# A change to a kernel

A Trainium2 kernel in Tile. Each change is traced through the code before it is run; then its result is given, and at the end why.

## The inputs

From the reference program:

~~~python
D_MODEL = 1024
BATCH = 1
SEQ = 512
DEPTH = 2
CHUNK = 64
N_MIXERS = 2
N_MAMBA = (DEPTH + 1) // 2
N_RWKV = DEPTH // 2
N_VRES = max(N_RWKV - 1, 0)
D_FF = 2816
FFN_HALF = 0.5
NORM_EPS = 1e-6
N_NORMS = 6
M_EXPAND = 2
M_D_INNER = M_EXPAND * D_MODEL
M_HEADDIM = 64
M_HEADS = M_D_INNER // M_HEADDIM
M_GROUPS = 8
M_HPG = M_HEADS // M_GROUPS
M_D_STATE = 128
M_D_CONV = 4
M_CONV_DIM = M_D_INNER + 2 * M_GROUPS * M_D_STATE
M_D_IN_PROJ = M_D_INNER + M_CONV_DIM + M_HEADS
M_DT_MIN = 0.001
M_DT_MAX = 0.1
M_NORM_EPS = 1e-5
R_HEAD = 64
R_HEADS = D_MODEL // R_HEAD
R_DECAY_LORA = 64
R_AAA_LORA = 64
R_MV_LORA = 32
R_GATE_LORA = 128
R_N_SHIFT = 6
R_LNX_EPS = 64e-5
R_L2_EPS = 1e-12
kernel_name = "hybrid_mamba2_rwkv7_macaron_sandwich"
_first_inputs = setup_inputs
_narrow_inputs = setup_inputs
~~~

The reference program's inputs, by name, type and shape:

~~~text
x: float32 [1, 512, 1024]
norms: float32 [2, 6, 1024]
ffn_w_in: float32 [2, 2, 1024, 5632]
ffn_w_out: float32 [2, 2, 2816, 1024]
m_in_proj: float32 [1, 1024, 6176]
m_conv_w: float32 [1, 4, 4096]
m_conv_b: float32 [1, 4096]
m_dt_bias: float32 [1, 32]
m_A_log: float32 [1, 32]
m_D: float32 [1, 32]
m_norm_w: float32 [1, 2048]
m_out_proj: float32 [1, 2048, 1024]
r_mix: float32 [1, 6, 1024]
r_w_rkv: float32 [1, 3, 1024, 1024]
r_w_o: float32 [1, 1024, 1024]
r_w0: float32 [1, 1024]
r_w1: float32 [1, 1024, 64]
r_w2: float32 [1, 64, 1024]
r_a0: float32 [1, 1024]
r_a1: float32 [1, 1024, 64]
r_a2: float32 [1, 64, 1024]
r_v0: float32 [0, 1024]
r_v1: float32 [0, 1024, 32]
r_v2: float32 [0, 32, 1024]
r_g1: float32 [1, 1024, 128]
r_g2: float32 [1, 128, 1024]
r_k_k: float32 [1, 1024]
r_k_a: float32 [1, 1024]
r_r_k: float32 [1, 16, 64]
r_lnx_w: float32 [1, 1024]
r_lnx_b: float32 [1, 1024]
~~~

## The kernel

This version passes the check below. Parts that the changes do not touch are left out, as marked.

~~~python
# ... lines 1 to 4 stand in the diff
import concourse.tile as tile
from concourse import mybir
from concourse.bass_utils import run_bass_kernel_spmd
F32 = mybir.dt.float32
F32R = mybir.dt.float32r
I32 = mybir.dt.int32
AF = mybir.ActivationFunctionType
ALU = mybir.AluOpType
PSUM = bass.MemoryType.PSUM
DRAM = bass.MemoryType.DRAM
P = 128
T = 512
HT = 256
HALF = (slice(0, 256), slice(256, 512))
SLAB = 1024
D = 1024
KD = D // P
# ... lines 22 to 33 left out
V_AL = V_DT + 1
V_MIX = V_AL + 32
V_W0 = V_MIX + 48
V_A0 = V_W0 + 8
V_KK = V_A0 + 8
V_KA = V_KK + 8
# ... lines 40 to 42 left out
V_END = V_LB + 8
# ... lines 44 to 46 left out
R_END = 1536
NP = 8
DECAY = float(np.exp(-0.5))
REPS = 64e-5
class Stream:
    def __init__(self, nc, raw, split, aps, ahead=6, split_ahead=4):
# ... lines 53 to 58 stand in the diff
        while len(self.loaded) < min(upto + 1, self.limit):
            ap = self.aps[len(self.loaded)]
            n = ap.shape[-1]
            t = self.raw.tile([P, SLAB], F32, tag="raw", name=f"raw{len(self.loaded)}")
            self.nc.sync.dma_start(t[:, :n], ap)
            self.loaded.append((t, n))
    def _split(self, upto):
        while len(self.parts) < min(upto + 1, self.limit):
            i = len(self.parts)
            self._load(i)
            t, n = self.loaded[i]
# ... lines 70 to 76 stand in the diff
    def resume(self):
        self.limit = len(self.aps)
        self._load(self.pos + 3)
    def get(self):
        i = self.pos
        self.pos += 1
        self._load(i + self.ahead)
        self._split(i + self.split_ahead)
        return self.parts[i]
class Stage:
    TAIL = 4
    def __init__(self, t, gi, scale):
        self.t, self.nc, self.gi, self.scale = t, t.nc, gi, scale
    def slabs(self):
        raise NotImplementedError
    def pre_x(self, hf, k):
        t, sl = self.t, HALF[hf]
        if hf == 0:
# ... lines 95 to 97 left out
            self.x.append((t.slot("xh", F32R), t.slot("xl", F32R)))
        g = t.vec[:, self.gi * 8 + k: self.gi * 8 + k + 1]
        xh, xl = self.x[k]
        self.nc.scalar.mul(xh[:, sl], t.h[k][:, sl], g)
        t.stt(xl[:, sl], t.h[k][:, sl], g, xh[:, sl].bitcast(F32), ALU.mult, ALU.subtract)
    def pre_rs(self, hf):
        self.nc.scalar.copy(self.rs[:, HALF[hf]], self.t.h_rstd(HALF[hf]))
    def head(self, hf):
        pass
    def body(self, nxt):
        raise NotImplementedError
class Trunk:
    def __init__(self, ctx, tc, ins, out, plan=("ffn0", "mamba", "ffn1", "ffn2", "rwkv", "ffn3")):
        nc = self.nc = tc.nc
        self.tc, self.ins = tc, ins
        self.const = ctx.enter_context(tc.tile_pool(name="const", bufs=1))
        self.small = ctx.enter_context(tc.tile_pool(name="small", bufs=4))
        self.ps = ctx.enter_context(tc.tile_pool(name="ps", bufs=8, space=PSUM))
        self.dram = ctx.enter_context(tc.tile_pool(name="dram", bufs=1, space=DRAM))
        raw = ctx.enter_context(tc.tile_pool(name="raw", bufs=4))
        split = ctx.enter_context(tc.tile_pool(name="split", bufs=8))
# ... lines 119 to 122 left out
        self.stream = Stream(nc, raw, split, [ap for s in stages for ap in s.slabs()])
        self.h = [self.slot("h") for _ in range(KD)]
        x = ins["x"].rearrange("p (k t) -> p k t", k=KD)
        self.vec = self.const.tile([P, V_END], F32, tag="vec", name="vec")
        self.cst = self.const.tile([P, C_END], F32, tag="cst", name="cst")
        nc.scalar.dma_start(self.vec, ins["vec"])
        for hf in range(2):
# ... lines 130 to 136 left out
        for hf in range(2):
# ... lines 138 to 141 left out
        for i, st in enumerate(stages):
            st.body(stages[i + 1] if i + 1 < len(stages) else Output(self, out))
    def slot(self, name, dtype=F32):
        return self.slots.tile([P, T], dtype, tag="s", name=name)
    def bank(self, name):
        return self.ps.tile([P, T], F32, tag="ps", name=name)
    def mm(self, out, lhsT, rhs, start, stop=True):
        self.nc.tensor.matmul(out, lhsT, rhs, start=start, stop=stop, skip_group_check=True)
    def mm3(self, out, w, x, start, stop):
        self.mm(out, w[0], x[0], start, False)
        self.mm(out, w[0], x[1], False, False)
        self.mm(out, w[1], x[0], False, stop)
    def parts(self, t):
        hh, hl = self.slot("hh", F32R), self.slot("hl", F32R)
# ... lines 156 to 158 left out
    def tt(self, out, a, b, op, eng=None):
        (eng or self.nc.vector).tensor_tensor(out=out, in0=a, in1=b, op=op)
    def stt(self, out, a, s, b, op0, op1):
        self.nc.vector.scalar_tensor_tensor(out=out, in0=a, scalar=s, in1=b, op0=op0, op1=op1)
# ... lines 163 to 175 left out
    def rows(self, acc, rb, ssq, nb, mean, eps):
# ... lines 177 to 184 left out
        for b in range(nb):
            self.mm(rb[:, b * P:(b + 1) * P], r[:, b:b + 1].broadcast_to([P, P]), self.ident, start=(b == 0))
        return rb
    def new_rs(self):
        self.rs_bank = self.bank("rs_bank")
    def h_rstd(self, sl, fast=False):
        nc = self.nc
        sqs = []
        for k in range(KD):
            s2 = self.slot("sq")[:, :HT]
            nc.scalar.square(s2, self.h[k][:, sl])
            if k % 2 if fast and k < 6 else k and not fast:
                self.tt(sqs[-1], sqs[-1], s2, ALU.add, nc.gpsimd)
            else:
                sqs.append(s2)
        b = self.rs_bank
        return self.rows(b[:, :8], b[:, HT:], sqs, 2, 1.0 / D, EPS)
    def post_norm(self, hf, acc, gi, scale, nxt):
        nc = self.nc
        sl = HALF[hf]
        tg = [self.slot("tg") for _ in range(4)]
        sq = self.slot("sq")
        for mp in range(4):
            a = acc[mp]
            if mp == 0:
                nc.scalar.square(sq, a)
            else:
                s2 = self.slot("sq2")
                nc.scalar.square(s2, a)
                self.tt(sq, sq, s2, ALU.add, nc.vector if mp == 3 else nc.gpsimd)
            for j in range(2):
                k = 2 * mp + j
                nc.vector.tensor_scalar(out=tg[mp][:, j * HT:(j + 1) * HT], in0=a[:, j * HT:(j + 1) * HT],
                                        scalar1=self.vec[:, gi * 8 + k: gi * 8 + k + 1], scalar2=None, op0=ALU.mult)
        if hf == 0:
            self.new_rs()
        b = self.rs_bank
        rb = self.rows(b[:, :8], b[:, HT:], [sq[:, :HT], sq[:, HT:]], 2, 1.0 / D / scale ** 2, EPS / scale ** 2)
        for k in range(KD):
            t = tg[k // 2][:, (k % 2) * HT:(k % 2 + 1) * HT]
# ... lines 225 to 233 stand in the diff
            self.mm3(o, [a[:, ms] for a in w], [a[:, HALF[hf]] for a in x], k == 0 and m % 2 == 0, k == nk - 1)
        for k in range(nk - tail):
            w = self.stream.get()
            x = get(k)
# ... lines 238 to 249 stand in the diff
            nxt.pre_rs(hf)
    def proj(self, outs, x, t0, n, m=P, step=P, first=True):
        for k in range(KD):
            for o, w, c in outs:
                self.mm3(o, [a[:, c + k * step: c + k * step + m] for a in w], [a[:, t0:t0 + n] for a in x[k]],
                         first and k == 0, k == KD - 1)
class Output(Stage):
    def __init__(self, t, out):
        self.t, self.nc = t, t.nc
        self.o = out.rearrange("p (k t) -> p k t", k=KD)
    def pre_x(self, hf, k):
        (self.nc.sync if k % 2 else self.nc.scalar).dma_start(self.o[:, k, HALF[hf]], self.t.h[k][:, HALF[hf]])
    def pre_rs(self, hf):
        pass
class Ffn(Stage):
    HEAD = 2
    def slabs(self):
        f = {0: 0, 4: 1, 6: 2, 10: 3}[self.gi]
        return [self.t.ins["win"][f, j] for j in range(2 * KF)] + [self.t.ins["wout"][f, j] for j in range(KF)]
    def head(self, hf):
        t = self.t
        if hf == 0:
            self.hw = [t.stream.get() for _ in range(2 * self.HEAD)]
            self.hb, self.hid = [], {}
        banks = [t.bank("head") for _ in range(self.HEAD)]
        for k in range(KD):
            for j in range(self.HEAD):
                for i in range(2):
                    ms = slice(k * P, (k + 1) * P)
                    t.mm3(banks[j][:, HALF[i]], [a[:, ms] for a in self.hw[2 * j + i]],
                          [a[:, HALF[hf]] for a in self.x[k]], k == 0 and i == 0, k == KD - 1)
        self.hb.append(banks)
    def gate(self, j, sl, n, gu):
# ... lines 283 to 286 left out
        t.tt(g, gu[0], self.rs[:, sl], ALU.mult)
# ... lines 288 to 292 left out
        for hf in range(2):
# ... lines 294 to 303 left out
class Mamba(Stage):
    def slabs(self):
        ins = self.t.ins
# ... lines 307 to 326 left out
        nc.scalar.activation(e, e, AF.Exp, scale=-1.0)
# ... lines 328 to 337 left out
    def body(self, nxt):
        t, nc = self.t, self.nc
        vec, rs = t.vec, self.rs
# ... lines 341 to 366 left out
        pr = t.bank("acumr")
        for c in range(4):
            t.mm(pr[:MH, c * P:(c + 1) * P], da[:, c * MH:(c + 1) * MH], t.tri, c == 0)
        ar = t.slot("ar")
# ... lines 371 to 384 left out
        def project(g):
            res = []
            for s in range(3):
                if g == 0 and s == 0:
                    raws = raw0
                else:
                    raws = []
                    for i in range(2):
                        o = t.bank("pj")
                        t.proj([(o, t.stream.get(), 0)], self.x, 0, T)
                        r = t.slot("raw")
                        t.tt(r, o, rs, ALU.mult)
                        raws.append(r)
                        if i == 0:
                            yield None
                for i, r in enumerate(raws):
                    if s == 0:
                        res.append(conv(r, 16 + 8 * i + g))
                    elif s == 1:
                        res.append(conv(r, 2 * g + i))
                    else:
                        nc.scalar.activation(r, r, AF.Silu)
                        res.append(r)
                yield None
            yield res
        def ssd(g, Bf, Cf, x0, x1, z0, z1):
            heads = range(4 * g, 4 * g + 4)
            hs = slice(4 * g, 4 * g + 4)
            rows, erows = [], []
# ... lines 414 to 457 left out
            st = []
# ... lines 459 to 470 left out
            ys, sqs = [], []
            for q, (xf, zf) in enumerate(((x0, z0), (x1, z1))):
                py = t.bank("y")
                for c in range(4):
                    for part in range(2):
                        if part and not c:
                            continue
                        for hh in range(2):
                            hl = 2 * q + hh
# ... lines 480 to 483 left out
                            else:
                                t.mm(o, st[c - 1][:, hl * 64:hl * 64 + 64], erows[hl][:, c * P:(c + 1) * P], False)
                y = t.slot("y")
                t.stt(y, xf, vec[:, V_D + 2 * g + q: V_D + 2 * g + q + 1], py, ALU.mult, ALU.add)
                t.tt(y, y, zf, ALU.mult, nc.gpsimd)
                s2 = t.slot("sq")
                nc.scalar.square(s2, y)
                ys.append(y)
                sqs.append(s2)
                yield
            t.tt(sqs[0], sqs[0], sqs[1], ALU.add, nc.gpsimd)
            yield
            rb = t.rows(t.bank("g_acc"), t.bank("g_rb"), [sqs[0]], 4, 1.0 / 256, MEPS)
            for q in range(2):
                nw = vec[:, V_NW + 2 * g + q: V_NW + 2 * g + q + 1]
                t.stt(ys[q], ys[q], nw, rb, ALU.mult, ALU.mult)
                nc.sync.dma_start(yn_d[2 * g + q], ys[q])
            yield
        prev = None
        for g in range(MG + 1):
            cur = None
            if g < MG:
                for cur in project(g):
                    if prev is not None:
                        next(prev, None)
            if prev is not None:
                for _ in prev:
                    pass
            prev = ssd(g, *cur) if cur is not None else None
        def get(k):
            y = t.slot("yn")
            nc.sync.dma_start(y, yn_d[k])
            return t.parts(y)
        t.out_phase(get, 2 * MG, self.gi + 1, self.scale, nxt)
class Rwkv(Stage):
    HEAD = 4
    TAIL = 6
    def slabs(self):
# ... lines 522 to 555 stand in the diff
        if hf == 0:
            self.hw = [t.stream.get() for _ in range(self.HEAD)]
            self.om = t.small.tile([P, 48], F32, tag="om", name="om", bufs=1)
# ... lines 559 to 570 stand in the diff
        vec = t.vec
        ps = lambda i, v: vec[:, v + i: v + i + 1]
        ls = lambda z, c: z[:, c * 64:(c + 1) * 64]
        h_d = t.dram.tile([KD, P, T], F32, tag="rh", name="rh")
        k_d = t.dram.tile([NP, P, T], F32, tag="rk", name="rk")
        gd = t.dram.tile([P, 4, NP, P], F32, tag="rgd", name="rgd")
# ... lines 577 to 581 left out
        for j in range(3):
            z = t.slot("rc")
            nc.sync.dma_start(z, t.ins["rcst"][:, j * T:(j + 1) * T])
            rc.append(z)
        for k in range(KD):
            nc.sync.dma_start(h_d[k], t.h[k])
        scan_mask = rc[0]
        m_ab, m_g = rc[1][:, 0:P], rc[1][:, P:P + 256]
        bones, cmat, sel = rc[2][:, 0:P], rc[2][:, P:2 * P], rc[2][:, 2 * P:2 * P + 2]
        sm = lambda nm, n: t.small.tile([P, n], F32, tag=nm, name=nm, bufs=1)
        hka, ka1, hwa = sm("hka", 8), sm("ka1", 8), sm("hwa", 16)
        nc.vector.tensor_scalar(out=hka, in0=vec[:, V_KA:V_KA + 8], scalar1=0.5, scalar2=None, op0=ALU.mult)
        nc.vector.tensor_scalar(out=ka1, in0=hka, scalar1=-1.0, scalar2=1.0, op0=ALU.mult, op1=ALU.add)
        nc.vector.tensor_scalar(out=hwa, in0=vec[:, V_W0:V_W0 + 16], scalar1=0.5, scalar2=None, op0=ALU.mult)
# ... lines 596 to 602 stand in the diff
                t.mm(acc[:, c:c + 2], sq[:, b * P:(b + 1) * P], sel, first and b == 0)
        def head_rows(out, r, j, nb):
            for b in range(nb):
                for h in range(2):
                    c = 2 * (nb * j + b) + h
                    t.mm(out[h * 64:h * 64 + 64, b * P:(b + 1) * P], r[:, c:c + 1].broadcast_to([P, 64]),
                         t.ident, b == 0)
            return out
        def key_out(i, bank):
            k, sq = t.slot("k"), t.slot("sq")
            nc.scalar.copy(k, bank)
            nc.scalar.activation(sq, bank, AF.Square, scale=ps(i, V_KK))
            nc.sync.dma_start(k_d[i], k)
            return sq
        def project(x):
# ... lines 618 to 642 stand in the diff
        wah = t.parts(hid)
# ... lines 644 to 649 stand in the diff
            z = t.stream.split.tile([P, SLAB], F32, tag=tag, name="abd")
            nc.gpsimd.memset(z, 0.0)
            abd.append(z)
        def lora2(rows, i):
            o = t.bank("lora2")
            t.mm3(o, [a[rows, i * P:(i + 1) * P] for a in w2a2], [a[rows, :] for a in wah], True, True)
            return o
        c8 = lambda z: z.rearrange("p (c t) -> p c t", c=8)
        qs = lambda z: z.rearrange("p (q s t) -> p q s t", q=4, s=2)
        near = lambda z: z.rearrange("p (q s t) -> p q s t", q=4, s=4)[:, :, 1:3, :]
        far = lambda z: z.rearrange("p (q s t) -> p q s t", q=4, s=4)[:, :, ::3, :]
        st, ks = {}, {}
# ... lines 662 to 685 stand in the diff
            nc.vector.tensor_scalar(out=a4[:, :, :, 0:1], in0=k4[:, :, :, 0:1], scalar1=-1.0, scalar2=None, op0=ALU.mult)
            b5 = abd[i % 2].rearrange("p (q s h t) -> p q s h t", q=4, s=2, h=2)
# ... lines 688 to 710 stand in the diff
            nc.sync.dma_start(gd[:, :, i, :], c4(gs))
        def invert():
            am = [t.slot("am") for _ in range(4)]
            gsrc = gd.rearrange("(c b s) q i (h t) -> c b (q i h) s t", c=2, b=2, h=2)
            for c2 in range(2):
                for bb in range(2):
# ... lines 717 to 719 left out
            tm = [t.stream.raw.tile([P, 32, 32], F32, tag="raw", name="tm") for _ in range(2)]
# ... lines 721 to 726 left out
            yield
            for s in range(1, 31):
                n = 31 - s
                for b in range(2):
                    t3 = tp[:, b, :s * n].rearrange("p (r t) -> p r t", r=s)
                    arow = am[2 * b + s // 16][:, (s % 16) * 32 + s + 1:(s % 16) * 32 + 32]
                    t.tt(t3, tm[b][:, 0:s, s:s + 1].broadcast_to([P, s, n]),
                         arow.unsqueeze(1).broadcast_to([P, s, n]), ALU.mult)
                    t.tt(tm[b][:, 0:s, s + 1:], tm[b][:, 0:s, s + 1:], t3, ALU.add)
                yield
            for b in range(2):
                nc.sync.dma_start(td[:, b], tm[b])
            rt = [t.slot("rt") for _ in range(2)]
            for j in range(2):
                nc.vector.tensor_copy(rt[j].rearrange("p (t s) -> p t s", t=16),
# ... lines 742 to 778 stand in the diff
        arb, tz = [], []
        for b in range(2):
            z2 = [t.stream.raw.tile([P, SLAB], F32, tag="raw", name="arb") for _ in range(2)]
            for z in z2:
                nc.gpsimd.memset(z, 0.0)
            arb.append([z2[j // 2][:, (j % 2) * T:(j % 2 + 1) * T] for j in range(4)])
            tz.append([t.slot("tz") for _ in range(2)])
            for z in tz[-1]:
                nc.gpsimd.memset(z, 0.0)
        sb = [t.slot("S") for _ in range(2)]
        for z in sb:
            nc.gpsimd.memset(z, 0.0)
        ys = [t.slot("y") for _ in range(NP)]
# ... lines 792 to 795 left out
        def load(cq, gq):
            un = units[cq, gq] = {"ar": [], "bk": []}
            for j in range(2):
                for nm, src in (("ar", ard), ("bk", bkd)):
                    z = t.slot(nm)
                    nc.sync.dma_start(z.rearrange("p (i x) -> p i x", i=2), src[cq, gq, :, 2 * j:2 * j + 2, :])
                    un[nm].append(z)
            for il in range(4):
                for h in range(2):
                    hp = slice(64 * h, 64 * h + 64)
                    nc.sync.dma_start(arb[gq][il][hp].rearrange("p (c h t) -> p c h t", c=2, h=2)[:, :, h, :],
                                      ard[cq, gq, hp, il, :].rearrange("p (c t) -> p c t", c=2))
        def prep(cq, gq):
            un = units[cq, gq]
            ar, bk, bd, tzz = un["ar"], un.pop("bk"), arb[gq], tz[gq]
            un["tz"] = tzz
            r11 = t.slot("r11")
            for c2 in range(2):
                ha = 1 - c2
                for bb in range(2):
                    dst = tzz[c2][ha * 64 + bb * 32:ha * 64 + bb * 32 + 32].rearrange("p (j t) -> p j t", j=8)
                    nc.sync.dma_start(dst[:, :, bb * 32:bb * 32 + 32],
                                      tsrc[c2, cq, gq * 4:gq * 4 + 4, :, bb].rearrange("i h s t -> s (i h) t"))
                nc.sync.dma_start(r11[ha * 64:ha * 64 + 32, :256].rearrange("p (j t) -> p j t", j=8),
                                  rsrc[c2, cq, gq * 4:gq * 4 + 4].rearrange("i h s t -> s (i h) t"))
            gs = []
            g4 = [t.stream.split.tile([P, SLAB], F32, tag="whi" if gq else "wlo", name="G") for _ in range(2)]
            for il in range(4):
                pm = t.bank("gram2")
                for c2 in range(2):
                    t.mm(pm[:, c2 * 256:(c2 + 1) * 256], part(bk, il)[:, c2 * P:(c2 + 1) * P],
                         bd[il][:, c2 * 256:(c2 + 1) * 256], c2 == 0)
                g = g4[il // 2][:, (il % 2) * T:(il % 2 + 1) * T]
                v = lambda z: z.rearrange("p (c h x) -> p c h x", c=2, h=2)
                t.tt(v(g), v(pm), m_g.rearrange("p (c x) -> p c x", c=2).unsqueeze(2).broadcast_to([P, 2, 2, P]), ALU.mult)
                gs.append(g)
                yield
            un["G"] = gs
            sav = [t.slot("sav") for _ in range(2)]
            pv = t.bank("vT")
            for il in range(4):
                for c2 in range(2):
                    t.mm(pv[c2 * 64:c2 * 64 + 64, il * P:(il + 1) * P], ls(vs[4 * gq + il], 2 * cq + c2), cmat, il == 0)
            for c2 in range(2):
                hv, ha = slice(c2 * 64, c2 * 64 + 64), slice(64 - c2 * 64, P - c2 * 64)
# ... lines 841 to 847 stand in the diff
                v = lambda z: z.rearrange("p (i c x) -> p i c x", i=2, c=2)
                i0 = 4 * gq + 2 * j
                t.tt(v(z), v(bk[j]), epc[:, i0:i0 + 2, 2 * cq:2 * cq + 2].unsqueeze(3).broadcast_to([P, 2, 2, P]),
                     ALU.mult, nc.gpsimd)
                bh.append(z)
            rk = t.slot("rk")
            for il in range(4):
                i = 4 * gq + il
                rv = rk[:, il * P:(il + 1) * P]
                for c2 in range(2):
                    o = 192 * c2
                    t.stt(rv[:, c2 * 64:c2 * 64 + 64], part(ar, il)[:, o:o + 64], ps(i, V_RK), part(bk, il)[:, o:o + 64],
                          ALU.mult, ALU.mult)
            yield
            pz = t.bank("Z")
            for c2 in range(2):
                r0 = (1 - c2) * 64
                for j in range(8):
                    g0 = c2 * 256 + (j % 2) * P + (1 - c2) * 64 + 32
                    t.mm(pz[r0 + 32:r0 + 64, j * 32:(j + 1) * 32], gs[j // 2][r0:r0 + 32, g0:g0 + 32],
                         r11[r0:r0 + 32, j * 32:(j + 1) * 32], j == 0)
            z = t.slot("z")
            for c2 in range(2):
                r0 = (1 - c2) * 64
                nc.scalar.copy(z[r0 + 32:r0 + 64, :256], pz[r0 + 32:r0 + 64, :256])
            yield
            bt = []
            for c2 in range(2):
                pb = t.bank("bT")
# ... lines 877 to 879 left out
                nc.scalar.copy(b, pb)
                bt.append(b)
                yield
            un["bt"] = bt
            pt = t.bank("T12")
            for c2 in range(2):
                r0 = (1 - c2) * 64
                for j in range(8):
                    t.mm(pt[r0:r0 + 32, j * 32:(j + 1) * 32], z[r0 + 32:r0 + 64, j * 32:(j + 1) * 32],
# ... lines 889 to 892 left out
                                      pt[r0:r0 + 32, :256].rearrange("p (j t) -> p j t", j=8))
            yield
            po = t.bank("bonus")
            t.mm(po, bones, rk, True)
            for il in range(4):
                vt = vs[4 * gq + il][:, cq * P:(cq + 1) * P]
# ... lines 899 to 905 stand in the diff
            v3 = lambda z: z.rearrange("p (i x) -> p i x", i=4)
            hcol = lambda j: slice(j * 64, j * 64 + 64)
            for c2 in range(2):
                n = 2 * cq + c2
                ha, hr = slice(64 - c2 * 64, P - c2 * 64), slice(c2 * 64, c2 * 64 + 64)
                gcol = lambda j, k: slice(c2 * 256 + (j % 2) * P + k * 64, c2 * 256 + (j % 2) * P + k * 64 + 64)
                sav = un["sav"][c2]
                xy = t.bank("xy")
                for il in range(4):
                    a = un["ar"][il // 2][:, (il % 2) * 256 + c2 * P:(il % 2) * 256 + (c2 + 1) * P]
                    t.mm(xy[:, il * P:(il + 1) * P], a, s[:, il * P:(il + 1) * P], il == 0)
                sd = t.slot("sd")
                t.tt(v3(sd), v3(s), epc[:, 4 * gq:4 * gq + 4, n].unsqueeze(2).broadcast_to([P, 4, P]), ALU.mult, nc.gpsimd)
                for j in range(8):
                    t.mm(xy[ha, hcol(j)], gs[j // 2][:, gcol(j, 1 - c2)], sav[:, hcol(j)], False)
                xs = t.slot("xs")
                nc.scalar.copy(xs, xy)
                yield
                psa = t.bank("sa")
                for j in range(8):
                    t.mm(psa[ha, hcol(j)], un["tz"][c2][:, hcol(j)], xs[:, hcol(j)], j == 0)
                nc.vector.tensor_copy(sav[ha], psa[ha])
                yield
                pss = t.bank("sp")
                for il in range(4):
                    cs = slice(il * P, (il + 1) * P)
                    t.mm(pss[:, cs], un["bt"][c2][:, cs], sav[:, cs], il == 0)
                for h in range(2):
                    q = lambda z: v3(z)[h * 64:h * 64 + 64, :, h * 64:h * 64 + 64]
                    t.tt(q(s), q(sd), q(pss), ALU.add)
                yield
                for j in range(8):
                    t.mm(xy[hr, hcol(j)], gs[j // 2][:, gcol(j, c2)], sav[:, hcol(j)], False)
                nc.scalar.copy(yt[hr], xy[hr])
                yield
            py = t.bank("yT")
            for il in range(4):
                nc.tensor.transpose(py[:, il * P:(il + 1) * P], yt[:, il * P:(il + 1) * P], ident)
            for il in range(4):
                nc.vector.tensor_copy(ys[4 * gq + il][:, cq * P:(cq + 1) * P], py[:, il * P:(il + 1) * P])
# ... lines 946 to 951 stand in the diff
            for gq in range(2):
                for il in range(4):
                    i = 4 * gq + il
                    sq = t.slot("sq")[:, :HT]
                    nc.scalar.square(sq, ys[i][:, sl])
                    col_sums(acc, i, sq, 2, i == 0)
                    if il % 2:
                        yield
            ms, r = (t.small.tile([P, 32], F32, tag=nm, name=nm) for nm in ("ms", "rr"))
            nc.vector.tensor_scalar(out=ms, in0=acc[:, :32], scalar1=1.0 / 64, scalar2=REPS, op0=ALU.mult, op1=ALU.add)
            t.rsqrt(r, ms)
            yield
            for i in range(NP):
                y = ys[i][:, sl]
                b = t.bank("fin")
                t.mm3(b[:, :HT], [a[:, i * P:(i + 1) * P] for a in g2], [a[:, sl] for a in gh], True, True)
                t.tt(y, y, head_rows(b[:, HT:], r, i, 2), ALU.mult)
# ... lines 969 to 1004 stand in the diff
    a["x"] = f("x")[0].T.reshape(KD, P, T).transpose(1, 0, 2).reshape(P, KD * T)
    a["win"] = f("ffn_w_in").reshape(4, KD, P, 2, KF, P).transpose(0, 4, 3, 2, 1, 5).reshape(4, 2 * KF, P, KD * P)
    a["wout"] = f("ffn_w_out").reshape(4, KF, P, D)
    w = f("m_in_proj")[0]
    a["mdt"] = w[:, 6144:].reshape(KD, P, MH).transpose(1, 0, 2).reshape(P, KD * MH)
    tiles = w[:, :6144].reshape(KD, P, 48, P).transpose(2, 1, 0, 3)
# ... lines 1011 to 1013 left out
    a["min"] = tiles[order].reshape(48, P, KD * P)
    a["mout"] = f("m_out_proj")[0].reshape(16, P, D)
    col = lambda v, n: v.reshape(n, P).T
    dtb = np.zeros((P, 1), np.float32)
    dtb[:MH, 0] = f("m_dt_bias")[0]
    a["vec"] = np.concatenate([
        f("norms").reshape(12, KD, P).transpose(2, 0, 1).reshape(P, 96),
# ... lines 1021 to 1026 left out
        f("r_mix")[0].reshape(6, KD, P).transpose(2, 0, 1).reshape(P, 48),
        *[col(f(n)[0].reshape(-1), 8) for n in ("r_w0", "r_a0", "r_k_k", "r_k_a", "r_r_k", "r_lnx_w", "r_lnx_b")],
    ], axis=1)
    sl = lambda v: v.reshape(KD, P, -1).transpose(1, 0, 2).reshape(P, -1)
    z = np.zeros((D, 64), np.float32)
    a["rl1"] = np.stack([sl(np.concatenate(v, axis=1)) for v in ((f("r_w1")[0], z), (z, f("r_a1")[0]), (f("r_g1")[0],))])
    a["rl2"] = np.stack([np.concatenate([f("r_w2")[0], f("r_a2")[0]], axis=0), f("r_g2")[0]])
    w = f("r_w_rkv")[0][[1, 0, 2]]
    a["rkrv"] = w.reshape(3, KD, P, 8, P).transpose(0, 3, 2, 1, 4).reshape(24, P, KD * P)
    a["rwo"] = f("r_w_o")[0].reshape(8, P, D)
# ... lines 1037 to 1040 left out
    c[:, R_SCAN:R_SCAN + T] = one(np.arange(T) % 64 != 0)
# ... lines 1042 to 1048 left out
        np.eye(P, dtype=np.float32), np.ones((P, P), np.float32), np.triu(np.ones((P, P), np.float32)),
    ], axis=1)
    return {k: np.ascontiguousarray(v) for k, v in a.items()}
def kernel(**inputs):
    nc = bacc.Bacc("TRN2", target_bir_lowering=False, num_devices=1)
    arrays = layouts(inputs)
    ins = {k: nc.dram_tensor(f"in_{k}_dram", v.shape, mybir.dt.from_np(v.dtype), kind="ExternalInput").ap()
# ... lines 1056 to 1062 left out
~~~

## The check

Each version is built for the chip and then run in the instruction-level simulator with its race detector on. The run must end, and the outputs must be finite and agree with the reference within bounds. A version can fail by a data race, a semaphore race, a deadlock, NaN or inf, wrong values, a read of memory that it has not written, or a refusal by the build. The simulator fills memory that was never written with NaN and refuses most reads of bytes that still belong to an earlier tile. Tile gives a tile its slot at its first write; tiles of one tag take their slots in the order in which the code first writes them, while other ready work may be reordered; a deadlock over slots is found when the kernel is built. The race detector takes semaphore waits and drains, with what follows from them, as order. Queue order serves between TensorE's matmuls and transposes, except in the row-tile case below; on another engine it does not order a compute instruction's write after an earlier compute instruction's read, whatever the distance. It also counts as data races, when nothing orders them, two engines on one PSUM bank and 32-partition quadrant, reads included; two matmuls from different row tiles of one tiling mode into one bank and quadrant; and two Pool instructions in which different Q7 cores both read or both write the same 16 partitions, the cores being counted from each operand's start partition. A wait on an engine's compute instruction covers its earlier compute instructions. Most reads of SBUF or PSUM bytes last written under another tensor's name are refused, padding included.

## Change 1, to the kernel above

~~~diff
--- before.py
+++ after.py
@@ -1,4 +1,5 @@
 from contextlib import ExitStack
+from itertools import chain
 import numpy as np
 import concourse.bass as bass
 import concourse.bacc as bacc
@@ -53,6 +54,7 @@
         self.nc, self.raw, self.split, self.aps = nc, raw, split, aps
         self.loaded, self.parts = [], []
         self.pos = 0
+        self.lo_eng = nc.vector
         self.ahead, self.split_ahead = ahead, split_ahead
         self.limit = len(aps)
     def _load(self, upto):
@@ -70,7 +72,7 @@
             hi = self.split.tile([P, SLAB], F32R, tag="whi", name=f"whi{i}")
             lo = self.split.tile([P, SLAB], F32R, tag="wlo", name=f"wlo{i}")
             self.nc.scalar.copy(hi[:, :n], t[:, :n])
-            self.nc.vector.tensor_tensor(out=lo[:, :n], in0=t[:, :n], in1=hi[:, :n].bitcast(F32), op=ALU.subtract)
+            self.lo_eng.tensor_tensor(out=lo[:, :n], in0=t[:, :n], in1=hi[:, :n].bitcast(F32), op=ALU.subtract)
             self.parts.append((hi, lo))
     def pause_after(self, n):
         self.limit = self.pos + n
@@ -225,9 +227,9 @@
             self.tt(t, t, rb, ALU.mult)
             self.tt(self.h[k][:, sl], self.h[k][:, sl], t, ALU.add, nc.vector if k == 0 else nc.gpsimd)
             nxt.pre_x(hf, k)
-    def out_phase(self, get, nk, gi, scale, nxt, tail=0):
+    def out_phase(self, get, nk, gi, scale, nxt, tail=0, side=None):
         tail = tail or nxt.TAIL
-        acc = [[self.bank(f"acc{hf}{mp}") for mp in range(4)] for hf in range(2)]
+        acc = [[self.bank(f"acc{hf}{mp}") for mp in range(4)] for hf in range(1 if side else 2)]
         def mm(hf, m, k, w, x):
             o = acc[hf][m // 2][:, (m % 2) * HT:(m % 2 + 1) * HT]
             ms = slice(m * P, (m + 1) * P)
@@ -238,12 +240,24 @@
             for m in range(KD):
                 for hf in range(2):
                     mm(hf, m, k, w, x)
-        ws = [self.stream.get() for _ in range(tail)]
-        xs = [get(k) for k in range(nk - tail, nk)]
+        ws, xs = [], []
         for hf in range(2):
-            steps = [(m, i) for m in range(KD) for i in range(tail)]
-            for m, i in sorted(steps, key=lambda s: s[1]) if tail == nk and hf == 0 else steps:
-                mm(hf, m, nk - tail + i, ws[i], xs[i])
+            if hf == 0:
+                for k in range(nk - tail, nk):
+                    ws.append(self.stream.get())
+                    xs.append(get(k))
+                    if side:
+                        for m in range(KD):
+                            mm(hf, m, k, ws[-1], xs[-1])
+                            next(side, None)
+            if side and hf == 0:
+                for _ in side:
+                    pass
+                acc.append([self.bank(f"acc1{mp}") for mp in range(4)])
+            else:
+                for m in range(KD):
+                    for i in range(tail):
+                        mm(hf, m, nk - tail + i, ws[i], xs[i])
             self.post_norm(hf, acc[hf], gi, scale, nxt)
         for hf in range(2):
             nxt.head(hf)
@@ -522,34 +536,28 @@
         ins = self.t.ins
         k, r, v = ([ins["rkrv"][8 * m + j] for j in range(8)] for m in range(3))
         (w1, a1, g1), (w2a2, g2) = ([ins[n][j] for j in range(c)] for n, c in (("rl1", 3), ("rl2", 2)))
-        return k[:6] + [w1] + k[6:] + [a1, w2a2] + r + v[:1] + [g1] + v[1:] + [g2] + [ins["rwo"][j] for j in range(8)]
+        return k[:6] + [w1] + k[6:] + [a1, w2a2] + r + v[:5] + [g1] + v[5:] + [g2] + [ins["rwo"][j] for j in range(8)]
     def pre_x(self, hf, k):
         pass
     def pre_rs(self, hf):
         pass
-    def mix1(self, i, k, sl, hh, hl):
-        t, u = self.t, self.u[k]
-        c = i * 8 + k
+    def mix(self, i, sl, xs, ks=range(KD)):
+        t, prev = self.t, None
         a, b = max(sl.start, 1), sl.stop
-        m = t.slot("xm")
-        self.nc.scalar.mul(m[:, sl], u[:, sl], self.om[:, c:c + 1])
-        t.stt(m[:, a:b], u[:, a - 1:b - 1], t.vec[:, V_MIX + c:V_MIX + c + 1], m[:, a:b], ALU.mult, ALU.add)
-        self.nc.scalar.copy(hh[:, sl], m[:, sl])
-        t.tt(hl[:, sl], m[:, sl], hh[:, sl].bitcast(F32), ALU.subtract, self.nc.gpsimd if k % 2 else self.nc.vector)
-    def pair(self):
-        return self.t.slot("xmh", F32R), self.t.slot("xml", F32R)
-    def mixed(self, i, ks=range(KD)):
-        res = []
+        def split(k, m, x):
+            self.nc.scalar.copy(x[0][:, sl], m[:, sl])
+            t.tt(x[1][:, sl], m[:, sl], x[0][:, sl].bitcast(F32), ALU.subtract, self.nc.gpsimd if k % 2 else self.nc.vector)
         for k in ks:
-            res.append(self.pair())
-            self.mix1(i, k, slice(0, T), *res[-1])
-        return res
-    def low(self, out, i, first, last):
-        t, w = self.t, self.t.stream.get()
-        for k in range(KD):
-            x = self.pair()
-            self.mix1(i, k, slice(0, T), *x)
-            t.mm3(out, [a[:, k * P:(k + 1) * P] for a in w], x, first and k == 0, last and k == KD - 1)
+            c, u, m = i * 8 + k, self.u[k], t.slot("xm")
+            if len(xs) <= k:
+                xs.append((t.slot("xmh", F32R), t.slot("xml", F32R)))
+            self.nc.scalar.mul(m[:, sl], u[:, sl], self.om[:, c:c + 1])
+            t.stt(m[:, a:b], u[:, a - 1:b - 1], t.vec[:, V_MIX + c:V_MIX + c + 1], m[:, a:b], ALU.mult, ALU.add)
+            if prev:
+                split(*prev)
+            prev = k, m, xs[k]
+            yield
+        split(*prev)
     def head(self, hf):
         t = self.t
         t0, sl = hf * HT, HALF[hf]
@@ -559,12 +567,14 @@
             self.nc.vector.tensor_scalar(out=self.om, in0=t.vec[:, V_MIX:V_MIX + 48], scalar1=-1.0, scalar2=1.0,
                                          op0=ALU.mult, op1=ALU.add)
             self.u = [t.slot("u") for _ in range(KD)]
-            self.xk = [self.pair() for _ in range(KD)]
+            self.xk = []
             self.pk = [t.bank("pk") for _ in range(self.HEAD)]
         rb = t.h_rstd(sl, True)
+        mx = self.mix(2, sl, self.xk)
         for k in range(KD):
             t.stt(self.u[k][:, sl], t.h[k][:, sl], t.vec[:, self.gi * 8 + k: self.gi * 8 + k + 1], rb, ALU.mult, ALU.mult)
-            self.mix1(2, k, sl, *self.xk[k])
+            next(mx)
+        next(mx, None)
         t.proj([(o[:, sl], w, 0) for o, w in zip(self.pk, self.hw)], self.xk, t0, HT, first=hf == 0)
     def body(self, nxt):
         t, nc = self.t, self.nc
@@ -596,7 +606,7 @@
         epc = t.small.tile([P, NP, 8], F32, tag="epc", name="epc", bufs=1)
         kss = sm("kss", 64)
         t.stream.split_ahead = 3
-        t.stream.pause_after(24)
+        t.stream.pause_after(25)
         def col_sums(acc, j, sq, nb, first):
             for b in range(nb):
                 c = 2 * (nb * j + b)
@@ -618,25 +628,30 @@
             o = t.bank("pj")
             t.proj([(o, t.stream.get(), 0)], x, 0, T)
             return o
-        sqs = [key_out(i, self.pk[i]) for i in range(4)]
-        o = project(self.xk)
-        sqs.append(key_out(4, o))
+        def low(out, x, first, last):
+            w = t.stream.get()
+            for k in range(KD):
+                t.mm3(out, [a[:, k * P:(k + 1) * P] for a in w], x[k], first and k == 0, last and k == KD - 1)
+        xw, xa, x, xv, xg = [], [], [], [], []
+        allt = slice(0, T)
+        mx = chain(self.mix(1, allt, xw), self.mix(4, allt, xa), self.mix(0, allt, x))
+        def step(g, n=1):
+            for _ in range(n):
+                next(g, None)
+        sqs = {i: key_out(i, self.pk[i]) for i in range(4)}
         kacc = t.bank("kacc")
-        for i in range(4):
-            col_sums(kacc, i, sqs[i], 4, i == 0)
-        o = project(self.xk)
-        sqs.append(key_out(5, o))
         pw = t.bank("lora")
-        self.low(pw, 1, True, False)
-        o = project(self.xk)
-        sqs.append(key_out(6, o))
-        for i in (4, 5):
-            col_sums(kacc, i, sqs[i], 4, False)
-        o = project(self.xk)
-        sqs.append(key_out(7, o))
-        self.low(pw, 4, False, True)
-        for i in (6, 7):
-            col_sums(kacc, i, sqs[i], 4, False)
+        for i in range(4, 8):
+            o = project(self.xk)
+            for j in list(sqs):
+                col_sums(kacc, j, sqs.pop(j), 4, j == 0)
+            step(mx, 5)
+            sqs[i] = key_out(i, o)
+            if i == 5:
+                low(pw, xw, True, False)
+        col_sums(kacc, 7, sqs.pop(7), 4, False)
+        low(pw, xa, False, True)
+        step(mx, 4)
         hid = t.slot("lh")
         nc.scalar.activation(hid[0:64], pw[0:64], AF.Tanh)
         nc.scalar.copy(hid[64:P], pw[64:P])
@@ -644,6 +659,7 @@
         nc.vector.tensor_scalar(out=kss, in0=kacc[:, :64], scalar1=1e-24, scalar2=None, op0=ALU.max)
         kr_n = sm("krn", 64)
         t.rsqrt(kr_n, kss)
+        step(mx, 9)
         w2a2 = t.stream.get()
         abd = []
         for tag in ("whi", "wlo"):
@@ -662,24 +678,28 @@
         def load_k(i):
             ks[i] = t.slot("k")
             nc.sync.dma_start(ks[i], k_d[i])
+        def rates(i):
+            lw, la = lora2(slice(0, 64), i), lora2(slice(64, P), i)
+            st[i] = [t.slot("sg"), t.slot("al"), t.slot("ep"), head_rows(t.bank("hrow"), kr_n, i, 4)]
+            sg, al = st[i][:2]
+            nc.scalar.activation(sg, lw, AF.Tanh, scale=0.5, bias=hwa[:, i:i + 1])
+            nc.scalar.activation(al, la, AF.Tanh, scale=0.5, bias=hwa[:, 8 + i:9 + i])
         def decay(i):
-            sg, al = t.slot("sg"), t.slot("al")
-            nc.scalar.activation(sg, lora2(slice(0, 64), i), AF.Tanh, scale=0.5, bias=hwa[:, i:i + 1])
-            nc.scalar.activation(al, lora2(slice(64, P), i), AF.Tanh, scale=0.5, bias=hwa[:, 8 + i:9 + i])
+            sg, al, e, _ = st[i]
             nc.vector.tensor_scalar(out=sg, in0=sg, scalar1=1.0, scalar2=None, op0=ALU.add)
             nc.vector.tensor_tensor_scan(out=sg, data0=scan_mask, data1=sg, initial=0.0, op0=ALU.mult, op1=ALU.add)
-            e = t.slot("ep")
             nc.scalar.activation(e, sg, AF.Exp, scale=-0.5 * DECAY)
             nc.scalar.activation(sg, sg, AF.Exp, scale=0.5 * DECAY)
-            nc.vector.tensor_copy(epc[:, i, :], c8(e)[:, :, 63])
-            st[i] = al, e, sg
-        def operands(i, pr):
-            al, e, en = st.pop(i)
+        def operands(i):
+            en, al, e, rows = st.pop(i)
             k = ks.pop(i)
             ar = t.stream.split.tile([P, SLAB], F32, tag="whi", name="ars")
             bk = t.stream.split.tile([P, SLAB], F32, tag="wlo", name="bks")
-            kr = t.slot("kr")
-            t.stt(kr, k, ps(i, V_KK), head_rows(t.bank("hrow"), kr_n, i, 4), ALU.mult, ALU.mult)
+            kr, m = t.slot("kr"), t.slot("m")
+            nc.scalar.activation(m, al, AF.Identity, scale=hka[:, i:i + 1], bias=ka1[:, i:i + 1])
+            t.stt(kr, k, ps(i, V_KK), rows, ALU.mult, ALU.mult)
+            t.tt(m, m, k, ALU.mult, nc.gpsimd)
+            t.tt(far(bk), qs(m), qs(en), ALU.mult, nc.gpsimd)
             a4, k4, e4 = near(ar), qs(kr), qs(e)
             for s in range(2):
                 t.stt(a4[:, :, s, 1:], k4[:, :, s, 1:], -1.0, e4[:, :, s, :63], ALU.mult, ALU.mult)
@@ -688,23 +708,24 @@
             for h in range(2):
                 hp = slice(h * 64, h * 64 + 64)
                 nc.scalar.copy(b5[hp, :, :, h, :], a4[hp])
-            m = t.slot("m")
-            nc.vector.tensor_scalar(out=m, in0=al, scalar1=hka[:, i:i + 1], scalar2=ka1[:, i:i + 1], op0=ALU.mult, op1=ALU.add)
             t.stt(al, al, 1.0, kr, ALU.add, ALU.mult)
             for s in range(2):
                 t.stt(near(bk)[:, :, s], qs(al)[:, :, s], 0.5, qs(en)[:, :, s], ALU.mult, ALU.mult)
-            t.tt(far(ar), qs(pr), e4, ALU.mult)
-            t.tt(m, m, k, ALU.mult, nc.gpsimd)
-            t.tt(far(bk), qs(m), qs(en), ALU.mult, nc.gpsimd)
+            nc.vector.tensor_copy(epc[:, i, :], c8(e)[:, :, 63])
+            st[i] = ar, bk, e
+        def finish_ops(i, pr):
+            ar, bk, e = st[i]
+            t.tt(far(ar), qs(pr), qs(e), ALU.mult)
             for d, z in ((ard, ar), (bkd, bk)):
                 nc.sync.dma_start(d[:, i // 4, :, i % 4, :].transpose([1, 0, 2]), z.rearrange("p (q x) -> p q x", q=4))
-            st[i] = bk
         def gram(i):
-            bk, bd = st.pop(i), abd[i % 2]
+            bk, bd = st.pop(i)[1], abd[i % 2]
             pm = t.bank("gram")
             for c in range(8):
                 c2, cq = c % 2, c // 2
                 t.mm(pm[c2 * 64:c2 * 64 + 64, cq * P:(cq + 1) * P], near(bk)[:, cq, c2, :], bd[:, c * P:(c + 1) * P], cq == 0)
+            return pm
+        def keep(i, pm):
             gs = t.slot("gs")
             c4 = lambda z: z.rearrange("p (c t) -> p c t", c=4)
             t.tt(c4(gs), c4(pm), m_ab.unsqueeze(1).broadcast_to([P, 4, P]), ALU.mult)
@@ -742,37 +763,43 @@
                                       tm[0][:, :, j * 16:(j + 1) * 16].transpose([0, 2, 1]))
                 nc.sync.dma_start(rd[:, j * 16:(j + 1) * 16, :], rt[j].rearrange("p (t s) -> p t s", t=16))
             yield
-        x, xv, vs, pr = self.mixed(0), [], [], {}
-        inv = None
+        vs, pr = [], None
+        inv = iter(())
+        mx = chain(self.mix(3, allt, xv), self.mix(5, allt, xg))
         load_k(0)
         for n in range(2 * NP):
             if n + 1 < NP:
                 load_k(n + 1)
-            if 0 <= n - 1 < NP:
-                operands(n - 1, pr.pop(n - 1))
-            if n == NP + 1:
+            if n < NP:
+                rates(n)
+            if 1 <= n <= NP:
+                operands(n - 1)
+                finish_ops(n - 1, pr)
+            if n < NP:
+                decay(n)
+            t.stream.lo_eng = nc.gpsimd if NP - 2 <= n < 2 * NP - 1 else nc.vector
+            o = project(x if n < NP else xv)
+            if 1 <= n <= NP:
+                pm = gram(n - 1)
+            if n >= 4:
+                step(mx, 2)
+            if 1 <= n <= NP:
+                keep(n - 1, pm)
+            if n == NP:
                 inv = invert()
             if n < NP:
-                decay(n)
-            if n >= 5 and len(xv) < KD:
-                xv += self.mixed(3, range(2 * n - 10, 2 * n - 8))
-            o = project(x if n < NP else xv)
-            if 0 <= n - 1 < NP:
-                gram(n - 1)
-            if n < NP:
-                pr[n] = o
+                pr = o
             else:
+                step(inv, 5)
                 v = t.slot("v")
                 nc.scalar.copy(v, o)
                 vs.append(v)
-            if n == NP:
+            if n == 2 * NP - 4:
                 pg = t.bank("lorag")
-                self.low(pg, 5, True, True)
+                low(pg, xg, True, True)
                 hid = t.slot("lg")
                 nc.scalar.activation(hid, pg, AF.Sigmoid)
                 gh = t.parts(hid)
-            for _ in range(6 if inv else 0):
-                next(inv, None)
         for _ in inv:
             pass
         ident = t.ident
@@ -841,7 +868,6 @@
                 nc.scalar.copy(sav[c2][hv], pv[hv])
                 nc.gpsimd.memset(sav[c2][ha], 0.0)
             un["sav"] = sav
-            yield
             bh = []
             for j in range(2):
                 z = t.slot("bh")
@@ -899,7 +925,7 @@
                 t.tt(vt, vt, po[:, il * P:(il + 1) * P], ALU.mult)
             un["y"] = t.slot("yt")
             yield
-        def chain(cq, gq):
+        def advance(cq, gq):
             un = units[cq, gq]
             s = sb[gq]
             gs, yt = un["G"], un["y"]
@@ -946,6 +972,7 @@
             del units[cq, gq]
             yield
         xo = []
+        g2 = t.stream.get()
         def finish(hf):
             sl = HALF[hf]
             acc = t.bank("vacc")
@@ -969,36 +996,42 @@
                 nc.vector.tensor_scalar(out=y, in0=y, scalar1=ps(i, V_LW), scalar2=ps(i, V_LB), op0=ALU.mult, op1=ALU.add)
                 t.tt(y, y, vs[i][:, sl], ALU.add, nc.gpsimd)
                 t.tt(y, y, b[:, :HT], ALU.mult)
-                if hf == 0:
-                    xo.append(self.pair())
-                nc.scalar.copy(xo[i][0][:, sl], y)
-                t.tt(xo[i][1][:, sl], y, xo[i][0][:, sl].bitcast(F32), ALU.subtract)
+                if hf:
+                    split(i, sl)
                 yield
+        def split(i, sl):
+            nc.scalar.copy(xo[i][0][:, sl], ys[i][:, sl])
+            t.tt(xo[i][1][:, sl], ys[i][:, sl], xo[i][0][:, sl].bitcast(F32), ALU.subtract)
         us = [(cq, gq) for cq in range(4) for gq in range(2)]
         load(*us[0])
         load(*us[1])
         for _ in prep(*us[0]):
             pass
-        for j, u in enumerate(us):
+        fin = finish(0)
+        for j in range(NP - 1):
             if j + 2 < NP:
                 load(*us[j + 2])
-            if j + 1 < NP:
-                side = prep(*us[j + 1])
-            else:
-                t.stream.resume()
-                g2 = t.stream.get()
-                side = finish(0)
-            for _ in chain(*u):
+            side = prep(*us[j + 1])
+            for _ in advance(*us[j]):
                 next(side, None)
+                if j >= 4:
+                    next(fin, None)
             for _ in side:
                 pass
-        for _ in finish(1):
+        t.stream.resume()
+        for _ in fin:
             pass
-        for k in range(KD):
-            t.h[k] = t.slot("h")
-            nc.sync.dma_start(t.h[k], h_d[k])
-        t.stream.split_ahead = 4
-        t.out_phase(lambda k: xo[k], KD, self.gi + 1, self.scale, nxt, tail=KD)
+        for i in range(NP):
+            xo.append((t.slot("xmh", F32R), t.slot("xml", F32R)))
+            split(i, HALF[0])
+        def last():
+            yield from advance(*us[-1])
+            yield from finish(1)
+            for k in range(KD):
+                t.h[k] = t.slot("h")
+                nc.sync.dma_start(t.h[k], h_d[k])
+            t.stream.split_ahead = 4
+        t.out_phase(lambda k: xo[k], KD, self.gi + 1, self.scale, nxt, tail=KD, side=last())
 def layouts(inputs):
     f = lambda n: np.asarray(inputs[n])
     a = {}
~~~

### Trace

1. The diff, in order.
 - Stream: `lo_eng` selects the engine of the low-part subtraction (tags raw, whi, wlo).
 - `out_phase`: takes a `side` generator, and acc1 banks are created after it (tag ps).
 - Slab order: `g1` moves behind `v[:5]`.
 - `mix1`/`pair`/`mixed` are replaced by a generator `mix`, which splits one k late (tag s), and `low` becomes a local function.
 - `head`: drives `mix(2)`.
 - `pause_after(25)`.
 - Key phase: `mx` chains mixes 1, 4 and 0; col_sums are interleaved.
 - `rates`/`decay`/`operands`/`finish_ops`/`gram`/`keep` are reorganised (s, ps, whi, wlo).
 - Main loop: a second `mx` chains mixes 3 and 5, stepped after `project`.
 - `prep` loses a yield; `chain` becomes `advance`; `g2` is fetched before `finish`.
 - The tail runs the last unit and `finish(1)` inside `out_phase`.

2. Slab order. The list is k0-5, w1, k6-7, a1, w2a2 (11), r (19), v0-4 (24), g1 (25), v5-7 (28), g2 (29), wo (37). `head` takes 4, so `pause_after(25)` gives a limit of 29, which includes g2. Gets: keys 4 and 5, `low` w1, keys 6 and 7, `low` a1, w2a2, eight r, v at n=8..12, g1 at n=12 (`2 * NP - 4`), v at n=13..15, then g2. Every get meets its own slab.

3. `lo_eng` on Pool for n=6..14: the operands are SBUF tiles from partition 0, so Pool may read and write them. Each core stays on its own 16 partitions, and Tile supplies the waits.

4. What one `next` on `mix` does. For each k it allocates `xm`, appends the pair to `xs`, runs `mul` and `stt`, then `if prev: split(*prev)`, sets `prev = k, m, xs[k]`, and yields. The first next writes no pair. The second splits k=0. The eighth appends pair 7 but splits only k=6. Pair 7 is written by `split(*prev)` after the loop, on the ninth next. So each consumer needs nine nexts before it.

5. `head`: eight `next(mx)` in the loop, then `next(mx, None)` makes nine, then `t.proj`. For half 1, `len(xs) <= k` is false, so the tiles are reused. Each half is fully written before its matmuls.

6. Key phase. `step(mx, 5)` runs at i=4,5,6,7: totals 5, 10, 15, 20. `low(pw, xw, ...)` stands after total 10; mix 1 finished on the 9th. `low(pw, xa, ...)` stands after 20; mix 4's last split came on the 17th. Mix 0 starts on the 17th as well, reaches its k=7 on the 24th (`step(mx, 4)`) and splits it on the 25th, inside `step(mx, 9)`. `project(x)` at n=0 comes later. These three close by count.

7. Main loop. Does mix 3 finish before `project(xv)`? The order per trip is `o = project(x if n < NP else xv)`, then gram, then `if n >= 4: step(mx, 2)`. First trips n=0..3: no step, and project reads x. n=4: project(x), nexts 1 and 2. n=5: 3 and 4. n=6: 5 and 6. n=7: 7 and 8. The eighth next appends pair 7, splits pair 6, and yields. n=8: `project(xv)` is called with eight nexts made.

8. What project reads at n=8. `t.proj([(o, t.stream.get(), 0)], x, 0, T)` runs k over all 8 and gives `mm3` the slices `[a[:, 0:512] for a in x[7]]`. Its three matmuls use `x[0]` twice and `x[1]` once. `xv` has length 8, so there is no index error. The only writers of `xv[7][0]` and `xv[7][1]` are the `scalar.copy` and the subtraction in `split`, and for k=7 they are issued by the ninth next, in n=8's `step(mx, 2)`, after those matmuls.

9. Could something else write pair 7 earlier? The tiles are fresh `t.slot("xmh", F32R)` and `t.slot("xml", F32R)`; `mul` and `stt` write only `m`. `load_k`, `operands` and `finish_ops` use other tiles. Could Tile move the later split ahead of the matmul? Dependences follow traced order, so a write traced after a read is held behind it, not before it. So nothing supplies these bytes before v project 0 reads them. The slots under tag s were used by other tiles, so the bytes are unwritten or belong to an earlier tile.

10. mix 5: the ninth next also starts mix 5. At n=12 the total is 18 before `low(pg, xg, ...)`, and mix 5's last split falls on the 17th. That consumer is in order, as are the v projects from n=9 on.

11. Tail banks: four acc0 banks, with xy and sa or sp from `advance`, later vacc and fin; fewer than 8 at once. acc1 is first written after `side` is drained.

12. Tail split slots: wo needs eight whi, while g2 holds one and the last unit's G two. Those are freed by `advance` and `finish(1)`, which depend on no later wo slab, since the acc0 banks are all opened at k=0. No cycle appears.

13. `fin` starts at j=4, after units 0..3 (cq 0 and 1), which fill ys columns 0..255. `split(i, HALF[0])` follows the drained `fin`, so half 0 of xo is written before `out_phase` reads it.

14. Weighing: the places outside the main loop close by count. The read of `xv[7]` in n=8's project is certain on every schedule, because its writer is traced only afterwards. The expected failure is a read of never-written or earlier-tile memory; a build refusal of that same read, or NaN from it, is less likely.

Verdict before the run: it reads memory that it has not written, or goes out of bounds (chance of passing: 4 in 100).

### Result

The version read memory that it had not written, or went out of bounds.

~~~text
RuntimeError: Attempt to read data for sbuf tensor xmh_15774 (id: 2075) accessed memory that's potentially conflicting with
  - xmh_14907 (line 147, 
~~~

## Trying a fix

Steps 7 to 9 already found this fault. The refused tensor `xmh_15774` is likely `xv[7][0]`, read by `project(xv)` at n=8 after eight nexts; `xmh_14907` is the earlier tile in those bytes. The message is cut at "line 147", so no reader is certain. The ninth next must precede that project.

~~~diff
--- before.py
+++ after.py
@@ -783,5 +783,5 @@
                 pm = gram(n - 1)
             if n >= 4:
-                step(mx, 2)
+                step(mx, 3 if n == NP - 1 else 2)
             if 1 <= n <= NP:
                 keep(n - 1, pm)
~~~

Totals become 2, 4, 6, 9 at n=4..7, so pair 7 of mix 3 is split before `project(xv)` at n=8. Mix 5 starts one next sooner and reaches 17 at n=11, before its consumer at n=12. Its first pair is taken after the last `project(x)`, when the pairs of `x` can leave their slots, so slot pressure rises little. A deadlock over tag s, or a fault in the reworked tail that this read hid, remains possible but less likely. Chance of passing: 80 in 100.

The patched version passed the check.

The run confirms that a ninth `next` in trip n=7 is enough under the simulator's check; the patched version was not run on a chip. It does not show which tensor index the message named. The patch cures the fault: the split of pair 7 now precedes `project(xv)` in the traced order. It keeps the generator and the stepping behind `project`, and gives up only the even two nexts in that trip. By the traced order, stepping mix 3 once more before n=8's `project` would also write the pair in time.

## Why change 1 failed

The deciding rule is the check's: most reads of bytes that still belong to an earlier tile are refused, this one among them. Tile orders accesses to the same bytes as they are traced, so it cannot bring a later write of those bytes in front of a read.

The old code was protected because `mixed(3, range(2 * n - 10, 2 * n - 8))` called `self.mix1`, which wrote both halves of a pair at once, and stood before `project`, finishing k=6 and 7 at n=8. By the code, a chip would be harmed too: its matmuls would take leftover bytes into the first v projection (not run).

The trace in hindsight. Steps 7 and 8 decided it, with step 4 giving the ninth-next rule. Recounted, the other places hold: key-phase totals 5, 10, 15, 20, with mix 0 ending on the 25th; in the failing version 18 nexts before `low(pg, xg, True, True)`, mix 5 ending on the 17th. Step 9 left open whether the bytes are unwritten or an earlier tile's; the message points to the second, as it names another `xmh`. No second fault was named; the patched version, which differs from the failing one in a single line, clears the other places under the simulator's check.

To carry over. When a loop is turned into a generator that finishes each item one `next` late, count the nexts made before each consumer, including the one after the last yield, and check whether the stepping stands before or after the consumer in the trip.
